# A change to a kernel

A Trainium2 kernel in raw Bass. Each change is traced through the code before it is run; then its result is given, and at the end why.

## The inputs

From the reference program:

~~~python
D_MODEL = 1024
BATCH = 1
SEQ = 512
DEPTH = 2
DEEPNORM_ALPHA = (2 * DEPTH) ** 0.25
DEEPNORM_BETA = (8 * DEPTH) ** -0.25
LN_EPS = 1e-5
CONV_CH = D_MODEL
CONV_WIDTH = 31
SSM_INNER = D_MODEL
SSM_HEAD_DIM = 64
SSM_HEADS = SSM_INNER // SSM_HEAD_DIM
SSM_GROUPS = 2
SSM_HPG = SSM_HEADS // SSM_GROUPS
SSM_STATE = 128
SSM_CONV = 4
SSM_CHUNK = 128
SSM_XBC = SSM_INNER + 2 * SSM_GROUPS * SSM_STATE
EVEN_IN = 2 * CONV_CH + SSM_INNER + SSM_XBC + SSM_HEADS
EVEN_MIX = CONV_CH + SSM_INNER
GLA_HEADS = 4
GLA_DK_TOTAL = D_MODEL // 2
GLA_DV_TOTAL = D_MODEL
GLA_DK = GLA_DK_TOTAL // GLA_HEADS
GLA_DV = GLA_DV_TOTAL // GLA_HEADS
GLA_RANK = 16
GLA_TAU = 16.0
GLA_CHUNK = 64
ODD_IN = 2 * GLA_DK_TOTAL + 2 * GLA_DV_TOTAL + GLA_RANK
MEM_LEN = 256
XA_HEADS = 4
XA_HEAD_DIM = D_MODEL // XA_HEADS
D_FF = 4 * D_MODEL
N_EVEN = (DEPTH + 1) // 2
N_ODD = DEPTH // 2
DEPTH_2 = 1
HEAD_DIM = 64
BLOCK = 128
RMS_EPS = 1e-6
SUBLN_EPS = 1e-5
A_HEADS = 4
B_HEADS = 8
B_KV_HEADS = 2
def setup_inputs(seed=0):
    out = dict(first_inputs(seed))
    for name, value in second_inputs(seed + 1).items():
        if name != "x":
            out[name + "_2"] = value
    return out
def setup_inputs(seed=0):
    import zlib
    import numpy as np
    out = dict(_drawn_inputs(seed))
    spreads = {}
    factors = {'even_conv_b': 8.0,
     'even_conv_ln_g': 8.0,
     'even_conv_ln_b': 8.0,
     'even_ssm_conv_b': 8.0,
     'even_d_skip': 8.0,
     'even_ssm_norm_g': 8.0,
     'odd_b_gate': 5.228,
     'odd_head_norm_g': 8.0,
     'b_forget_2': 8.0,
     'lambda_q1_2': 8.0,
     'lambda_k1_2': 6.87,
     'lambda_q2_2': 5.862,
     'lambda_k2_2': 4.373,
     'subln_gain_2': 4.721,
     'sinks_2': 6.835}
    for name, (base, spread) in spreads.items():
        noise = np.random.default_rng([zlib.crc32(name.encode()), seed]).standard_normal(out[name].shape)
        drawn = base * np.exp(spread * noise) if base else spread * noise
        out[name] = __import__('jax').numpy.asarray(drawn.astype(out[name].dtype))
    for name, factor in factors.items():
        out[name] = (out[name] * factor).astype(out[name].dtype)
    return out
~~~

## The kernel

This version passes the check below. Parts that the changes do not touch are left out, as marked.

~~~python
from contextlib import ExitStack
import concourse.bass as bass
from concourse import mybir
F32 = mybir.dt.float32
F32R = mybir.dt.float32r
ALU = mybir.AluOpType
ACT = mybir.ActivationFunctionType
AX = mybir.AxisListType
P = 128
T = 512
TT = T // P
D = 1024
# ... lines 13 to 18 left out
CONV_W = 31
SSM_W = 4
SH = 16
# ... lines 22 to 24 left out
MEM = 256
# ... lines 26 to 61 left out
    for hd in range(GH):
# ... lines 63 to 84 left out
PLAN = weight_plan()
# ... lines 86 to 93 left out
for _n, _p in enumerate(PLAN):
    if _n == FIRST_PANEL["xk0"]:
        CONV_CHUNK = _c
# ... lines 97 to 99 left out
ROW_PIECES, _r = [], 0
for _p in PLAN:
    ROW_PIECES.append(_r)
# ... lines 103 to 109 stand in the diff
    def tile(c):
        return [("bc", c, q) for q in range(4)] + [("cb", c), ("xs", c, 0), ("xs", c, 1), ("bt", c)]
    e += [("acs",)] + tile(0)
# ... lines 113 to 119 left out
    def ln(name):
        return [("turn", name, k) for k in range(KC)]
    def attention(i):
        out = units("x" + str(i), range(TT), 2, 2)
        return out + [("xpv", i, j) for j in range(KC)]
    def units(name, us, ns, nt, pv=False):
        us = list(us)
# ... lines 127 to 139 stand in the diff
    for hd in range(GH):
        e += [("gate", hd + 1)] if hd + 1 < GH else []
        for t in range(TT):
            e += [("gatt", hd, t), ("gkv", hd, t, 0)] + ([("gkv", hd, t, 1)] if t + 1 < TT else [])
            e += [("go", hd, t - 1)] if t else [("gt", hd - 1, j) for j in range(2)] if hd else []
        e += [("go", hd, TT - 1)]
        e += [("kend", hd + 1)] if hd + 1 < GH else [("gt", hd, j) for j in range(2)]
    e += ln("m1") + attention(1) + ln("a1")
# ... lines 148 to 155 stand in the diff
assert len(AUX) == len(AUX_PLAN)
# ... lines 157 to 163 stand in the diff
ROW_NORMS = ["m0", "a0", "f0", "m1", "a1", "f1"]
PARAMS = [(0, "ln_g", 48), (0, "ln_b", 48),
          (1, "even_conv_ln_g", 8), (1, "even_conv_ln_b", 8), (1, "even_conv_b", 8), (1, "even_ssm_conv_b", 12),
# ... lines 167 to 174 left out
def stage_end_chunk(name):
    last = max(n for n, p in enumerate(PLAN) if p[0] == name)
# ... lines 177 to 185 left out
def build(nc, w, out):
    with ExitStack() as ctx:
# ... lines 188 to 205 left out
        y_plain = shared("y_plain", [P, KC * T], F32, x_at + 3 * 4 * KC * T)
# ... lines 207 to 221 left out
        mxs = sb("mxs", [P, 3, 4])
        rs = sb("rs", [P, 3, 4])
        sm = sb("sm", [P, 20, SH])
# ... lines 225 to 238 left out
        aux_done = sem("aux_done")
# ... lines 240 to 252 left out
        S = {n: sem(n) for n in names}
# ... lines 254 to 265 left out
        U = area(0, KC, T + CONV_W - 1)
# ... lines 267 to 294 left out
        PR = area(8192, 2, XH * MEM)
# ... lines 296 to 304 left out
        GB = area(12288, T)
# ... lines 306 to 310 left out
        QK = area(0, KC, T)
        BV = area(4096, TT, T)
        BG = area(6144, TT, T)
# ... lines 314 to 319 left out
        YT = area(12288, TT, T)
        EX = area(14336, 2, 2, T)
        PT = area(16384, 2, T)
        GATE = h[:, :, :].rearrange("p a b -> p (a b)").rearrange("p (k n) -> p k n", n=T)
        NC = area(17408, T)
        RB = area(17408, 2 * P)
        R = area(17920, T)
# ... lines 327 to 333 stand in the diff
            return par[:, at:at + 1]
        def raw_value(n):
            return 16 * sum(2 if PLAN[m][4] == UP or PLAN[m][0] == "conv_in" else 4 if PLAN[m][1] == "w_in_2q" else 1
# ... lines 337 to 346 left out
        def wait_aux(eng, key):
            eng.wait_ge(aux_done, AUX[key] + 1)
            return paux[AUX[key] % AUX_BANKS]
        def chunk_read(eng, c):
            eng.wait_ge(chunk_free[c % GEMM_BANKS], c // GEMM_BANKS + 1)
        def aux_read(eng, *key):
            eng.wait_ge(aux_free[AUX[key] % AUX_BANKS], AUX[key] // AUX_BANKS + 1)
        def free_chunk(ins, c):
            ins.then_inc(chunk_free[c % GEMM_BANKS], 1)
        def free_aux(ins, key):
            ins.then_inc(aux_free[AUX[key] % AUX_BANKS], 1)
        @block.sync
        def _(sp):
            def load(n):
                stage, name, row, col, kind = PLAN[n]
# ... lines 362 to 401 left out
        def _(pool):
            steps = [0]
            def step(ins):
                steps[0] += 1
                ins.then_inc(pool_step, 1)
                pool.wait_ge(pool_step, steps[0])
# ... lines 408 to 427 left out
            def full_rows(n):
                name = ROW_NORMS[n]
                pool.wait_ge(gain_loaded, 32 * (n + 1))
                wait_aux(pool, ("turn", name, KC - 1))
# ... lines 432 to 458 left out
        def _(pe):
# ... lines 460 to 466 left out
            def next_aux(*key):
                a = at["aux"]
                assert AUX_PLAN[a] == key, (AUX_PLAN[a], key)
                if a >= AUX_BANKS:
                    pe.wait_ge(aux_free[a % AUX_BANKS], a // AUX_BANKS)
                at["aux"] += 1
                return paux[a % AUX_BANKS]
# ... lines 474 to 594 left out
            def turn(dst, src):
                return pe.transpose(dst, src, ident[0:src.shape[0], 0:src.shape[0]])
            def layer_sums(name, n):
                pe.wait_ge(S["sum_in"], KC * (n + 1))
                for i in range(2):
                    pe.matmul(next_aux("ln", name, i)[:, :], ones[:, :], CONV_SUM[:, i, :], start=True, stop=True)\
                      .then_inc(aux_done, 1)
            def turn_rows(name, src):
                n = ROW_NORMS.index("f1" if name == "rms" else name)
                dst = [next_aux("turn", name, k) for k in range(4)]
                for t in range(TT):
                    pe.wait_ge(row_xn, TT * n + t + 1)
                    for k in range(4):
                        ins = turn(dst[k][:, t * P:(t + 1) * P], src[:, t, k * P:(k + 1) * P])
                        if t == TT - 1:
                            ins.then_inc(aux_done, 1)
            def turn_column(name, src, k):
# ... lines 612 to 614 left out
                ins.then_inc(aux_done, 1)
# ... lines 616 to 631 left out
            def turned_memory():
                pe.wait_ge(S["mem_loaded"], 16)
                for e in range(4):
# ... lines 635 to 639 left out
                    ins.then_inc(aux_done, 1)
# ... lines 641 to 647 left out
            for k in range(KC):
# ... lines 649 to 651 left out
                ins.then_inc(aux_done, 1)
            gemm("conv_in", x_hi, x_lo, panels=1, ready=lambda k: aux_read(pe, "x", k))
            pe.wait_ge(S["par_loaded"], 16 * len(PARAMS))
            for g in range(4):
                turn(next_aux("par", g)[:, 0:PAR_ROWS[g]], par_in[0:PAR_ROWS[g], g, :]).then_inc(aux_done, 1)
            gemm("conv_in", x_hi, x_lo, panels=1)
            def small_rows(key, n, heads):
# ... lines 659 to 663 left out
                ins.then_inc(aux_done, 1)
# ... lines 665 to 670 left out
            ins.then_inc(aux_done, 1)
            def running_sums():
# ... lines 673 to 676 left out
                pe.matmul(dst[:, TT * SH:2 * TT * SH], ones[:, :], steps, start=True, stop=True)\
                  .then_inc(aux_done, 1)
            def sums_as_rows(c):
                for q in range(4):
# ... lines 681 to 684 left out
                    ins.then_inc(aux_done, 1)
# ... lines 686 to 705 left out
            def tile_operands(c):
# ... lines 707 to 714 left out
                ins.then_inc(aux_done, 1)
                for half in range(2):
# ... lines 717 to 719 left out
                    ins.then_inc(aux_done, 1)
# ... lines 721 to 723 left out
                ins.then_inc(aux_done, 1)
# ... lines 725 to 745 left out
            for c in range(TT):
# ... lines 747 to 751 left out
                for g in range(2):
# ... lines 753 to 756 left out
                    ins.then_inc(aux_done, 1)
                    if c:
                        pe.matmul(next_aux("yo", c, g)[:, :], XB[:, 10 + g, tok], ST[:, g, :], start=True, stop=True)\
                          .then_inc(aux_done, 1)
                memory_steps(1)
                if c + 1 < TT:
                    pe.wait_ge(S["xw_ready"], c + 1)
                    aux_read(pe, "bt", c)
                    for g in range(2):
                        pe.matmul(next_aux("st", c, g)[:, :], BT[:, g, :], XW[:, 8 * g:8 * g + 8, :],
                                  start=True, stop=True).then_inc(aux_done, 1)
# ... lines 768 to 772 left out
                for g in range(2):
# ... lines 774 to 776 left out
                    ins.then_inc(aux_done, 1)
# ... lines 778 to 785 left out
            def cross_attention(i):
# ... lines 787 to 791 left out
                def scores(t):
                    for e in range(2):
# ... lines 794 to 799 left out
                        ins.then_inc(aux_done, 1)
                scores(0)
                for t in range(TT):
                    if t + 1 < TT:
                        scores(t + 1)
                    pe.wait_ge(S["p_ready"], UNIT[(name, t)] + 1)
                    for m in range(2):
# ... lines 807 to 810 left out
                        ins.then_inc(aux_done, 1)
                aux_read(pe, name, "T", TT - 1, 1)
                for j in range(KC):
# ... lines 814 to 817 left out
                    ins.then_inc(aux_done, 1)
# ... lines 819 to 832 left out
            def gate(hd):
                pe.matmul(next_aux("gate", hd)[:, :], gate2[:, hd * P:(hd + 1) * P], GL[0:16, :],
                          start=True, stop=True).then_inc(aux_done, 1)
            def keys_to_end(hd):
# ... lines 837 to 840 left out
                ins.then_inc(aux_done, 1)
            def turned_head(hd):
                pe.wait_ge(S["o_ready"], hd + 1)
                for j in range(2):
# ... lines 845 to 847 left out
                    ins.then_inc(aux_done, 1)
# ... lines 849 to 863 left out
            def tile_products(hd, t):
                e, tok = hd % 2, slice(t * P, (t + 1) * P)
                pe.matmul(next_aux("gatt", hd, t)[:, 0:P], GENB[e][:, tok], GQ[:, hd, tok], start=True, stop=True)\
                  .then_inc(aux_done, 1)
# ... lines 868 to 870 left out
                for half in range(2 if t + 1 < TT else 1):
                    a, b = 64 * half, 64 * half + 64
                    pe.matmul(next_aux("gkv", hd, t, half)[:, 0:GV], GKT[e][a:b, t, :], GVV[a:b, e, t, :],
                              start=True, stop=True).then_inc(aux_done, 1)
            def tile_output(hd, t):
# ... lines 876 to 883 left out
                pe.matmul(dst[:, 0:GV], GQO[e][:, tok], GS[:, (2 * t + 1) % 4, :], start=False, stop=True)\
                  .then_inc(aux_done, 1)
# ... lines 886 to 912 left out
            def gate_products(b, upto):
                while at["gate"] < upto:
# ... lines 915 to 919 left out
                    ins = product3(at["dst"][:, :], w_hi[:, s % W_SLOTS, k, :], w_lo[:, s % W_SLOTS, k, :],
                                   x_hi[:, k, :], x_lo[:, k, :], k == 0, k == KC - 1)
# ... lines 922 to 947 stand in the diff
            def turned_output(name, b, n):
                pe.wait_ge(S["y_tm_ready"], n + 1)
                for j in range(4):
                    dst = next_aux(name, j)
                    for t in range(TT):
                        ins = turn(dst[:, t * P:(t + 1) * P], YT[:, t, j * P:(j + 1) * P])
                    ins.then_inc(aux_done, 1)
# ... lines 955 to 960 left out
            def scores_a(u):
                hd, t = u
                for m in range(2):
# ... lines 964 to 970 stand in the diff
                return ins
            def values_a(u, dst):
                hd, t = u
                e = UNIT[("A", u)] % 2
                for kt in range(t + 1):
                    ins = pe.matmul(dst[:, 0:P], PT[:, e, kt * P:(kt + 1) * P], BV[:, kt, hd * P:(hd + 1) * P],
                                    start=(kt == 0), stop=(kt == t))
                return ins
            units("a", [(hd, t) for hd in range(4) for t in range(TT)], scores_a, turns_a, values_a)
# ... lines 980 to 984 left out
            def scores_b(u):
                j, t = u
                for g in range(2):
                    a = 64 * g
                    lo_key = max(t - 1, 0) * P
# ... lines 990 to 996 stand in the diff
                        s = slice(g * 256 + kk * P, g * 256 + (kk + 1) * P)
                        ins = turn(dst[:, s], row[:, s])
                return ins
            def values_b(u, dst):
                j, t = u
                e = UNIT[("B", u)] % 2
                for g in range(2):
                    for kk in range(1 if t == 0 else 0, 2):
                        s = slice(g * 256 + kk * P, g * 256 + (kk + 1) * P)
                        ins = pe.matmul(dst[:, g * 64:(g + 1) * 64], PT[:, e, s],
# ... lines 1007 to 1016 left out
            for t in range(TT):
                ins = turn(dst[:, 8 * t:8 * t + 8], NC[0:8, t * P:(t + 1) * P])
            ins.then_inc(aux_done, 1)
# ... lines 1020 to 1022 left out
            dst = next_aux("cc")
            for t in range(TT):
                for s in range(t + 1):
                    ins = pe.matmul(dst[:, 8 * t:8 * t + 8], (triu if s == t else ones)[:, :], sm[:, s, 0:8],
# ... lines 1027 to 1047 stand in the diff
                for t in range(TT):
# ... lines 1049 to 1059 stand in the diff
            assert at["panel"] == NPANEL and at["aux"] == len(AUX_PLAN)
        @block.scalar
        def _(act):
            at = dict(step=0, split=0, gate=0, ln=0, sq=0)
            def step(ins):
                at["step"] += 1
                ins.then_inc(act_step, 1)
                act.wait_ge(act_step, at["step"])
            def split_chunk():
                s = at["split"]
                if s < 2 * NPANEL:
# ... lines 1071 to 1084 left out
                    if PLAN[n][4] in (RMA, RMB):
                        act.activation(piece(w_hi, s), raw_piece(n, s % 2), ACT.Copy).then_inc(w_hi_ready, 1)
                    else:
                        act.activation(w_hi[:, s % W_SLOTS, :, :],
                                       raw[:, n % RAW_SLOTS, :, (s % 2) * P:(s % 2 + 1) * P],
                                       ACT.Copy).then_inc(w_hi_ready, 1)
# ... lines 1091 to 1113 left out
            def normalised(dst, gain, bias, func=ACT.Identity, eps=0, rms=False, after=None, more=True,
# ... lines 1115 to 1121 left out
                act.activation(LN[:, 2, :], LN[:, 2, :], ACT.Exp, scale=-0.5).then_inc(S["ln_rstd"], 1)
# ... lines 1123 to 1138 left out
            def first_part(dst, src):
                return lambda k: act.activation(dst[:, k, :], src(k), ACT.Copy).then_inc(S["ln_hi"], 1)
# ... lines 1141 to 1145 left out
            def row_scale(name, t):
                act.wait_ge(row_var, TT * ROW_NORMS.index(name) + t + 1)
                step(act.activation(rstd[:, 1, t:t + 1], mean_var[:, t, 1:2], ACT.Ln, bias=cst[:, 0:1]))
                act.activation(rstd[:, 0, t:t + 1], rstd[:, 1, t:t + 1], ACT.Exp, scale=-0.5).then_inc(row_rstd, 1)
            def column(name, k):
                if name == "rms":
                    bank = wait_aux(act, ("turn", name, k))
                    operand_hi(x_hi[:, k, :], bank[:, :], x_hi_done, par_col("norm_gain_2", k))
                else:
                    aux_read(act, "turn", name, k)
                    act.activation(x_hi[:, k, :], XF[k % 2], ACT.Copy).then_inc(x_hi_done, 1)
# ... lines 1157 to 1229 left out
            for k in range(KC):
# ... lines 1231 to 1233 left out
                act.activation(x_hi[:, k, :], bank[:, :], ACT.Copy).then_inc(x_hi_done, 1)
# ... lines 1235 to 1240 left out
            def conv_first(f):
                if f == KC - 1:
                    bank = wait_chunk(act, CONV_CHUNK)
                    act.wait_ge(S["conv_sum"], f - 3)
                    free_chunk(act.activation(CV[:, f % 4, :], bank[:, :], ACT.Identity,
                                              bias=par_col("even_conv_b", f)), CONV_CHUNK)
# ... lines 1247 to 1250 left out
                act.activation(CV[:, f % 4, :], U[:, f, 0:T], ACT.Identity, scale=par_col("even_conv_w", f),
                               bias=par_col("even_conv_b", f)).then_inc(S["conv_first"], 1)
# ... lines 1253 to 1272 left out
            act.activation(row16[:, 1, :], row16[:, 1, :], ACT.Exp).then_inc(S["a_ready"], 1)
            act.wait_ge(S["dt_abs"], 1)
            step(act.activation(work[:, 17940:18004], work[:, 17940:18004], ACT.Exp, scale=-1.0))
            act.activation(work[:, 17940:18004], work[:, 17940:18004], ACT.Ln, bias=1.0).then_inc(S["dt_soft"], 1)
# ... lines 1277 to 1279 left out
            for j in range(XC):
# ... lines 1281 to 1288 left out
                act.activation(TMP[:, j % 2, :], XB[:, j, 0:T], ACT.Identity, scale=par_col("even_ssm_conv_w", j),
                               bias=par_col("even_ssm_conv_b", j)).then_inc(S["xbc_first"], 1)
# ... lines 1291 to 1330 left out
            def differences(c):
                act.wait_ge(S["seg_ready"], 1)
                for q in range(4):
                    bank = wait_aux(act, ("bc", c, q))
                    for j in range(4):
                        hd = 4 * q + j
                        ins = act.activation(M[:, hd, :], bank[:, j * P:(j + 1) * P], ACT.Relu, scale=-1.0,
                                             bias=sm[:, c, hd:hd + 1])
                    free_aux(ins, ("bc", c, q))
            def decays(c):
                aux_read(act, "bc", c, 3)
                act.activation(M, M, ACT.Exp, scale=-1.0).then_inc(S["decay_ready"], 1)
# ... lines 1343 to 1420 left out
            normalised(lambda k: U[:, k, CONV_W - 1:], lambda k: par_col("even_conv_ln_g", k),
                       lambda k: par_col("even_conv_ln_b", k), ACT.Silu,
                       after=first_part(y_hi, lambda k: U[:, k, CONV_W - 1:]),
# ... lines 1424 to 1435 left out
            def cross_attention(i):
# ... lines 1437 to 1443 left out
                def exps(t):
                    un = UNIT[(name, t)]
                    act.wait_ge(S["unit_max"], un + 1)
                    for hd in range(XH):
                        key = (name, "S", t, hd // 2)
                        ins = act.activation(PR[:, t % 2, hd * MEM:(hd + 1) * MEM],
                                             wait_aux(act, key)[:, (hd % 2) * MEM:(hd % 2 + 1) * MEM], ACT.Exp,
                                             bias=mxs[:, un % 2, hd:hd + 1], accum_out=rs[:, un % 2, hd:hd + 1])
# ... lines 1452 to 1510 left out
            def gate_log(hd):
# ... lines 1512 to 1514 left out
                act.activation(b, b, ACT.Ln, bias=1.0).then_inc(S["eb_ready"], 1)
            def gate_exps(hd):
# ... lines 1517 to 1520 left out
                for n in range(8):
                    ins = act.activation(GKT[e].rearrange("p a b -> p (a b)")[:, 64 * n:64 * n + 64],
                                         GB[:, 64 * n:64 * n + 64], ACT.Exp, scale=-1.0,
                                         bias=GB[:, 64 * n + 63:64 * n + 64])
# ... lines 1525 to 1537 left out
            def square_tile(hd, t):
                aux_read(act, "go", hd, t)
                step(act.activation(area(17920, GV), GY[:, t, :], ACT.Square,
                                    accum_out=sm[:, 8, TT * hd + t:TT * hd + t + 1]))
# ... lines 1542 to 1557 left out
            for hd in range(GH):
# ... lines 1559 to 1577 left out
                act.activation(sm[:, 9, cols], sm[:, 9, cols], ACT.Exp, scale=-0.5).then_inc(S["gla_rstd"], 1)
# ... lines 1579 to 1623 left out
            act.activation(lam[:, 0:2], lam[:, 0:2], ACT.Exp).then_inc(S["lam_ready"], 1)
            for n_, b in enumerate("abc"):
# ... lines 1626 to 1640 left out
                if b == "c":
                    bank = wait_aux(act, ("fc_rows",))
                    free_aux(act.activation(NC[0:8, :], bank[0:8, :], ACT.Copy), ("fc_rows",))
                for stage, dst, func in ((f"v_{b}", BV, ACT.Copy), (f"g_{b}", BG, ACT.Silu)):
                    if stage not in FIRST_PANEL:
                        continue
                    if stage == "g_c":
                        logs()
                        act.wait_ge(S["c_abs"], 1)
                        step(act.activation(sm[:, 12:14, :], sm[:, 12:14, :], ACT.Exp, scale=-1.0))
                        act.activation(sm[:, 12:14, :], sm[:, 12:14, :], ACT.Ln, bias=1.0).then_inc(S["c_soft"], 1)
                    for n in range(2):
                        split_to(FIRST_PANEL[stage] + n + 1)
                        for t2 in range(2):
                            c = stage_chunk(stage) + 2 * n + t2
                            bank = wait_chunk(act, c)
# ... lines 1657 to 1681 stand in the diff
                    aux_read(act, "A", "PV", us[n])
                    col = t * 4 + hd
                    act.activation(PT[:, UNIT[("A", us[n])] % 2, 0:P], YT[:, t, hd * P:(hd + 1) * P], ACT.Square,
                                   accum_out=sm[:, 8, col:col + 1]).then_inc(S["y_squared"], 1)
                    act.wait_ge(S["y_squared"], n + 1)
                first = FIRST_PANEL[f"gm_{b}"]
                def gate_rows(upto):
                    while at["gate"] < upto:
# ... lines 1690 to 1698 left out
                        free_chunk(act.activation(GATE[:, f, :], bank[:, :], ACT.Copy), c)
# ... lines 1700 to 1704 left out
                for u in us[:AHEAD[b]]:
                    exps(u)
                for n, u in enumerate(us):
                    if b == "a" and n:
# ... lines 1709 to 1721 stand in the diff
                if b == "a":
                    square_unit(len(us) - 1)
                    step(act.activation(sm[:, 9, :], sm[:, 8, :], ACT.Ln, bias=cst[:, 0:1], scale=1.0 / P))
                    act.activation(sm[:, 9, :], sm[:, 9, :], ACT.Exp, scale=-0.5).then_inc(S["ya_rstd"], 1)
                gate_rows(KC)
                for j in range(4):
                    bank = wait_aux(act, (B + "t", j))
# ... lines 1729 to 1741 left out
            for half in range(2):
                rows_split("w_o", half=half)
                for t in range(TT):
                    n = FIRST_PANEL["w_o"] + 2 * half + 1
                    chunk_read(act, CHUNK0[n] + t)
                    step(act.activation(SQUARES[:, 0:512], h[:, t, 512 * half:512 * half + 512], ACT.Square,
                                        accum_out=sm[:, half, t:t + 1]))
# ... lines 1749 to 1762 left out
        def _(dve):
            at = dict(step=0, split=0, prod=0, tap=0, ln=0, sq=0, hr=0, xh=0, yh=0, lh=0, ws=0)
            def step(ins):
                at["step"] += 1
                ins.then_inc(dve_step, 1)
                dve.wait_ge(dve_step, at["step"])
# ... lines 1769 to 1879 left out
            def columns(name, ks, beside=lambda k: None):
                r = (0 if name == "rms" else ROW_NORMS.index(name)) * KC
                def scaled(k):
                    bank = wait_aux(dve, ("turn", name, k))
# ... lines 1884 to 1909 left out
            def over(v, n):
                return v.unsqueeze(1).broadcast_to([P, n, v.shape[1]])
# ... lines 1912 to 1923 left out
            def taps(count):
                for _ in range(count):
# ... lines 1926 to 1931 left out
                    for f in (2 * p, 2 * p + 1):
# ... lines 1933 to 1935 left out
                        last = i == CONV_W - 1
# ... lines 1937 to 2126 left out
            def cross_attention(i):
# ... lines 2128 to 2130 left out
                def maxima(t):
                    e2 = UNIT[(name, t)] % 2
                    for e in range(2):
                        bank = wait_aux(dve, (name, "S", t, e))
                        ins = dve.tensor_reduce(mxs[:, e2, 2 * e:2 * e + 2],
                                                bank[:, :].rearrange("p (a b) -> p a b", b=MEM), AX.X, ALU.max,
                                                negate=True)
                    ins.then_inc(S["unit_max"], 1)
                maxima(0)
                for t in range(TT):
# ... lines 2141 to 2143 left out
                    pr = PR[:, t % 2, :].rearrange("p (a b) -> p a b", b=MEM)
                    dve.tensor_tensor(pr, pr, spread(rs[:, e2, :], MEM), ALU.mult).then_inc(S["p_ready"], 1)
# ... lines 2146 to 2296 left out
            dve.tensor_reduce(lam[:, 0:2], prod, AX.X, ALU.add).then_inc(S["lam_sum"], 1)
# ... lines 2298 to 2302 left out
            for n_, b in enumerate("abc"):
                B = b.upper()
                for stage in (f"qk_{b}", f"kv_{b}", f"v_{b}", f"g_{b}"):
                    if stage == "g_c":
                        bank = wait_aux(dve, ("fc",))
# ... lines 2308 to 2319 left out
                if b == "c":
                    bank = wait_aux(dve, ("cc",))
# ... lines 2322 to 2325 left out
                def maxima(u):
# ... lines 2327 to 2336 left out
                    elif b == "b":
                        row = unit_row(b, u)
                        off = P if t == 0 else 0
                        for g in range(2):
                            bank = wait_aux(dve, ("B", "S", u, g))
                            s = slice(g * 256 + off, (g + 1) * 256)
                            free_aux(dve.scalar_tensor_tensor(row[:, s], RB[:, off:256],
                                                              0.5 ** (hd + 4 * g + 1), bank[:, off:256],
                                                              ALU.mult, ALU.add), ("B", "S", u, g))
                        aux_read(dve, "B", "S", u, 1)
                        m = mxs[:, e, 0:2]
                        step(dve.tensor_reduce(m, row.rearrange("p (a b) -> p a b", a=2)[:, :, off:], AX.X, ALU.max))
# ... lines 2349 to 2362 stand in the diff
                    n = (u[1] + 1) * P
                    dve.wait_ge(S["unit_exp"], UNIT[(B, u)] - 2 * TT + 1)
                    if b == "a":
                        step(dve.reciprocal(rs[:, e, 2:4], rs[:, e, 0:2]))
                        step(dve.scalar_tensor_tensor(rs[:, e, 1:2], rs[:, e, 0:1], rs[:, e, 3:4], lam[:, 2:3],
                                                      ALU.mult, ALU.mult))
                        dve.scalar_tensor_tensor(EX[:, e, 0, 0:n], EX[:, e, 1, 0:n], rs[:, e, 1:2], EX[:, e, 0, 0:n],
                                                 ALU.mult, ALU.add).then_inc(S["p_ready"], 1)
                    elif b == "b":
# ... lines 2372 to 2378 stand in the diff
                    bank = wait_aux(dve, (B, "PV", u))
                    if b == "a":
                        ins = dve.tensor_scalar(YT[:, t, hd * P:(hd + 1) * P], bank[:, 0:P], rs[:, e, 2:3], None,
                                                ALU.mult)
                    elif b == "b":
                        for g in range(2):
                            s = slice(256 * g + 64 * hd, 256 * g + 64 * hd + 64)
# ... lines 2386 to 2394 stand in the diff
                        dve.engine_nop().then_inc(S["y_tm_ready"], 1)
                def gated(n):
                    hd, t = us[n]
                    s = slice(P * hd, P * hd + P)
                    dve.wait_ge(S["y_squared"], n + 1)
                    at["step"] += 1
# ... lines 2401 to 2425 stand in the diff
                    dve.wait_ge(dve_step, at["step"])
                    dve.wait_ge(S["ya_rstd"], 1)
                    rows = YT.rearrange("p t (h d) -> p t h d", d=P)
                    for t in range(TT):
                        ins = dve.tensor_tensor(rows[:, t], rows[:, t], spread(sm[:, 9, 4 * t:4 * t + 4], P), ALU.mult)
                    ins.then_inc(S["y_tm_ready"], 1)
                for j in range(4):
                    bank = wait_aux(dve, (B + "t", j))
                    free_aux(operand_lo(y_hi[:, j, :], y_lo[:, j, :], bank[:, :], y_hi_done, "yh",
# ... lines 2435 to 2484 left out
        elif n in ("ln_g", "ln_b", "final_gain_2"):
# ... lines 2486 to 2498 left out
~~~

## The check

Each version is built for the chip and then run in the instruction-level simulator with its race detector on. The run must end, and the outputs must be finite and agree with the reference within bounds. A version can fail by a data race, a semaphore race, a deadlock, NaN or inf, wrong values, a read of memory that it has not written, or a refusal by the build. The simulator fills memory that was never written with NaN and refuses most reads of bytes that still belong to an earlier tile.

## Change 1, to the kernel above

~~~diff
--- before.py
+++ after.py
@@ -103,7 +103,7 @@
     _r += {RMA: 2, RMB: 1}.get(_p[4], 0)
 def stage_chunk(name):
     return CHUNK0[FIRST_PANEL[name]]
-AHEAD = dict(a=1, b=2, c=2)
+AHEAD = dict(a=1, b=2, c=1)
 def aux_plan():
     e = [("x", k) for k in range(KC)] + [("par", i) for i in range(4)] + [("dt_rows",), ("dt",)]
     e += [("mem", j) for j in range(4)]
@@ -127,13 +127,13 @@
         ahead = AHEAD.get(name.lower(), 1)
         out = [(name, "S", u, j) for u in us[:ahead] for j in range(ns)]
         for n, u in enumerate(us):
-            if name == "C" and u[1] == 1 and u[0] + 1 < 8:
-                out += [("cb_c", u[0] + 1)]
             turns = [(name, "T", u, j) for j in range(nt)]
             scores = [(name, "S", us[n + ahead], j) for j in range(ns)] if n + ahead < len(us) else []
             out += turns + scores if ahead == 2 else scores + turns
             if pv:
                 out += [(name, "PV", u)]
+            if name == "C" and u[1] < 2 and u[0] + 1 < 4:
+                out += [("cb_c", 2 * u[0] + 2 + u[1])]
         return out
     e += ln("m0") + attention(0) + ln("a0") + ln("f0")
     e += [("glow",), ("gate", 0), ("kend", 0)]
@@ -148,8 +148,8 @@
     e += ln("rms")
     e += units("A", [(hd, t) for hd in range(4) for t in range(TT)], 2, 1, True) + [("At", j) for j in range(4)]
     e += units("B", [(hd, t) for hd in range(4) for t in range(TT)], 2, 1, True) + [("Bt", j) for j in range(4)]
-    e += [("fc_rows",), ("fc",), ("cc",), ("cb_c", 0)]
-    e += units("C", [(hd, t) for hd in range(8) for t in range(TT)], 1, 1, True) + [("Ct", j) for j in range(4)]
+    e += [("fc_rows",), ("fc",), ("cc",), ("cb_c", 0), ("cb_c", 1)]
+    e += units("C", [(pr, t) for pr in range(4) for t in range(TT)], 2, 2, True) + [("Ct", j) for j in range(4)]
     return e
 AUX_PLAN = aux_plan()
 AUX = {key: n for n, key in enumerate(AUX_PLAN)}
@@ -157,7 +157,7 @@
 UNITS = ([("x0", t) for t in range(TT)] + [("x1", t) for t in range(TT)]
          + [("A", (hd, t)) for hd in range(4) for t in range(TT)]
          + [("B", (hd, t)) for hd in range(4) for t in range(TT)]
-         + [("C", (hd, t)) for hd in range(8) for t in range(TT)])
+         + [("C", (pr, t)) for pr in range(4) for t in range(TT)])
 UNIT = {key: n for n, key in enumerate(UNITS)}
 def gate_steps(b, n, units):
     return KC + (KC * KC - (2 if b == "a" else 1) * KC) * (n + 1) // units
@@ -327,7 +327,10 @@
         def unit_slot(b, u):
             return UNIT[(b.upper(), u)] % (AHEAD[b] + 1)
         def unit_row(b, u):
-            return (EX[:, 0, 0, :], EX[:, 1, 0, :], EX[:, 0, 1, :] if b == "b" else NC)[unit_slot(b, u)]
+            return (EX[:, 0, 0, :], EX[:, 1, 0, :], EX[:, 0, 1, :])[unit_slot(b, u)]
+        KEY_SUMS = y_plain[:, 2048:4096].rearrange("p (a b) -> p a b", b=T)
+        def pair_weights(u, g):
+            return PT[:, g, :] if UNIT[("C", u)] % 2 == 0 else y_plain[:, T * g:T * g + T]
         def par_col(name, i=0):
             g, r = PAR_AT[name]
             at = sum(PAR_ROWS[:g]) + r + i
@@ -922,26 +925,29 @@
                     if k == KC - 1:
                         ins.then_inc(chunk_done, 1)
                     at["gate"] += 1
-            def units(b, us, scores, turns, values, before=lambda u: None):
+            def units(b, us, scores, turns, values, after=lambda u: None):
                 name = b.upper()
                 for u in us[:AHEAD[b]]:
                     scores(u)
                 gate_products(b, gate_steps(b, -1, len(us)))
                 for n, u in enumerate(us):
-                    before(u)
-                    if b == "a":
+                    if b != "b":
                         if n + 1 < len(us):
                             scores(us[n + 1])
                         gate_products(b, (gate_steps(b, n - 1, len(us)) + gate_steps(b, n, len(us))) // 2)
+                    if b == "a":
                         pe.wait_ge(S["p_ready"], UNIT[(name, u)] + 1)
                     else:
                         pe.wait_ge(S["unit_exp"], UNIT[(name, u)] - 2 * TT + 1)
-                    turns(u, next_aux(name, "T", u, 0)).then_inc(aux_done, 1)
-                    if b != "a" and n + 2 < len(us):
+                    for g in range(2 if b == "c" else 1):
+                        turns(u, next_aux(name, "T", u, g), g).then_inc(aux_done, 1)
+                    if b == "b" and n + 2 < len(us):
                         scores(us[n + 2])
                     gate_products(b, gate_steps(b, n, len(us)))
-                    aux_read(pe, name, "T", u, 0)
+                    for g in range(2 if b == "c" else 1):
+                        aux_read(pe, name, "T", u, g)
                     values(u, next_aux(name, "PV", u)).then_inc(aux_done, 1)
+                    after(u)
                 gate_products(b, KC * KC)
                 at["gate"] = 0
                 at["panel"] += 4
@@ -964,7 +970,7 @@
                     a = 64 * m
                     pe.matmul(next_aux("A", "S", u, m)[:, 0:(t + 1) * P], QK[a:a + 64, hd, t * P:(t + 1) * P],
                               QK[a:a + 64, 4 + hd, 0:(t + 1) * P], start=True, stop=True).then_inc(aux_done, 1)
-            def turns_a(u, dst):
+            def turns_a(u, dst, g):
                 e = UNIT[("A", u)] % 2
                 for kt in range(u[1] + 1):
                     ins = turn(dst[:, kt * P:(kt + 1) * P], EX[:, e, 0, kt * P:(kt + 1) * P])
@@ -990,7 +996,7 @@
                     off = P if t == 0 else 0
                     pe.matmul(next_aux("B", "S", u, g)[:, off:256], QK[a:a + 64, j, t * P:(t + 1) * P],
                               QK[a:a + 64, 4, lo_key:(t + 1) * P], start=True, stop=True).then_inc(aux_done, 1)
-            def turns_b(u, dst):
+            def turns_b(u, dst, _):
                 row = unit_row("b", u)
                 for g in range(2):
                     for kk in range(1 if u[1] == 0 else 0, 2):
@@ -1027,21 +1033,23 @@
                                     start=(s == 0), stop=(s == t))
             ins.then_inc(aux_done, 1)
             def scores_c(u):
-                hd, t = u
-                a = 64 * (hd % 2)
-                pe.matmul(next_aux("C", "S", u, 0)[:, 0:(t + 1) * P], QK[a:a + 64, hd // 2, t * P:(t + 1) * P],
-                          QK[a:a + 64, 4 + hd // 2, 0:(t + 1) * P], start=True, stop=True).then_inc(aux_done, 1)
-            def turns_c(u, dst):
-                row = unit_row("c", u)
+                pr, t = u
+                for g in range(2):
+                    a = 64 * g
+                    pe.matmul(next_aux("C", "S", u, g)[:, 0:(t + 1) * P], QK[a:a + 64, pr, t * P:(t + 1) * P],
+                              QK[a:a + 64, 4 + pr, 0:(t + 1) * P], start=True, stop=True).then_inc(aux_done, 1)
+            def turns_c(u, dst, g):
+                e = unit_slot("c", u)
                 for kt in range(u[1] + 1):
-                    ins = turn(dst[:, kt * P:(kt + 1) * P], row[:, kt * P:(kt + 1) * P])
+                    ins = turn(dst[:, kt * P:(kt + 1) * P], EX[:, e, g, kt * P:(kt + 1) * P])
                 return ins
             def values_c(u, dst):
-                hd, t = u
-                e = UNIT[("C", u)] % 2
-                for kt in range(t + 1):
-                    ins = pe.matmul(dst[:, 0:64], PT[:, e, kt * P:(kt + 1) * P], BV[:, kt, hd * 64:(hd + 1) * 64],
-                                    start=(kt == 0), stop=(kt == t))
+                pr, t = u
+                for g in range(2):
+                    s = slice((2 * pr + g) * 64, (2 * pr + g) * 64 + 64)
+                    for kt in range(t + 1):
+                        ins = pe.matmul(dst[:, 64 * g:64 * g + 64], pair_weights(u, g)[:, kt * P:(kt + 1) * P],
+                                        BV[:, kt, s], start=(kt == 0), stop=(kt == t))
                 return ins
             def key_sums(hd):
                 dst = next_aux("cb_c", hd)
@@ -1049,11 +1057,12 @@
                     ins = turn(dst[:, t * P:(t + 1) * P], sm[:, 4 + t, hd:hd + 1].broadcast_to([P, P]))
                 ins.then_inc(aux_done, 1)
             def next_key_sums(u):
-                if u[1] == 1 and u[0] + 1 < 8:
-                    key_sums(u[0] + 1)
+                if u[1] < 2 and u[0] + 1 < 4:
+                    key_sums(2 * u[0] + 2 + u[1])
             aux_read(pe, "cc")
             key_sums(0)
-            units("c", [(hd, t) for hd in range(8) for t in range(TT)], scores_c, turns_c, values_c, next_key_sums)
+            key_sums(1)
+            units("c", [(pr, t) for pr in range(4) for t in range(TT)], scores_c, turns_c, values_c, next_key_sums)
             turned_output("Ct", "c", 2)
             gemm_rows("w_o", x_hi, x_lo,
                       ready=lambda k: pe.wait_ge(x_ready, KC * 5 + UP_ORDER.index(k) + 1))
@@ -1657,25 +1666,22 @@
                             free_chunk(act.activation(dst[:, 2 * t2:2 * t2 + 2, n * PANEL:(n + 1) * PANEL],
                                                       bank[:, :].rearrange("p (t n) -> p t n", t=2), func), c)
                 logs()
-                us = [(hd, t) for hd in range(8 if b == "c" else 4) for t in range(TT)]
+                us = [(hd, t) for hd in range(4) for t in range(TT)]
                 B = b.upper()
                 def exps(u):
                     e = unit_slot(b, u)
                     hd, t = u
                     act.wait_ge(S["unit_max"], UNIT[(B, u)] + 1)
-                    if b == "a":
+                    if b != "b":
                         for m in range(2):
                             v = EX[:, e, m, 0:(t + 1) * P]
                             ins = act.activation(v, v, ACT.Exp, bias=mxs[:, e, m:m + 1], accum_out=rs[:, e, m:m + 1])
-                    elif b == "b":
+                    else:
                         for g in range(2):
                             v = unit_row(b, u)[:, g * 256 + (P if t == 0 else 0):(g + 1) * 256]
                             act.activation(v, v, ACT.Exp, bias=mxs[:, e, g:g + 1], accum_out=rs[:, e, g:g + 1])
                             ins = act.activation(rs[:, e, 2 + g:3 + g], row16[:, 1, hd + 4 * g:hd + 4 * g + 1],
                                                  ACT.Exp, bias=mxs[:, e, g:g + 1])
-                    else:
-                        v = unit_row(b, u)[:, 0:(t + 1) * P]
-                        ins = act.activation(v, v, ACT.Exp, bias=mxs[:, e, 0:1], accum_out=rs[:, e, 0:1])
                     ins.then_inc(S["unit_exp"], 1)
                 def square_unit(n):
                     hd, t = us[n]
@@ -1709,13 +1715,18 @@
                         square_unit(n - 1)
                     e = UNIT[(B, u)] % 2
                     bank = wait_aux(act, (B, "T", u, 0))
-                    if b == "b":
+                    if b == "c":
+                        free_aux(act.activation(pair_weights(u, 0)[:, 0:(u[1] + 1) * P], bank[:, 0:(u[1] + 1) * P],
+                                                ACT.Copy), (B, "T", u, 0))
+                        bank = wait_aux(act, (B, "T", u, 1))
+                        src, dst = bank[:, 0:(u[1] + 1) * P], pair_weights(u, 1)[:, 0:(u[1] + 1) * P]
+                    elif b == "b":
                         lo = P if u[1] == 0 else 0
                         src = bank[:, :].rearrange("p (g n) -> p g n", g=2)[:, :, lo:]
                         dst = PT[:, e, :].rearrange("p (g n) -> p g n", g=2)[:, :, lo:]
                     else:
                         src, dst = bank[:, 0:(u[1] + 1) * P], PT[:, e, 0:(u[1] + 1) * P]
-                    free_aux(act.activation(dst, src, ACT.Copy), (B, "T", u, 0))
+                    free_aux(act.activation(dst, src, ACT.Copy), (B, "T", u, 1 if b == "c" else 0))
                     if n + AHEAD[b] < len(us):
                         exps(us[n + AHEAD[b]])
                     gate_rows(gate_steps(b, n, len(us)) // KC)
@@ -2349,14 +2360,16 @@
                         step(dve.tensor_tensor(m, m, row16[:, 1, hd:hd + 5:4], ALU.max))
                         ins = dve.tensor_scalar(m, m, -1.0, None, ALU.mult)
                     else:
-                        row = unit_row(b, u)
-                        bank = wait_aux(dve, ("C", "S", u, 0))
-                        free_aux(dve.scalar_tensor_tensor(row[:, 0:n], EX[:, hd % 2, 1, 0:n],
-                                                          sm[:, 4 + t, hd:hd + 1], bank[:, 0:n], ALU.add, ALU.add),
-                                 ("C", "S", u, 0))
+                        for g in range(2):
+                            bank = wait_aux(dve, ("C", "S", u, g))
+                            free_aux(dve.scalar_tensor_tensor(EX[:, e, g, 0:n], KEY_SUMS[:, 2 * (hd % 2) + g, 0:n],
+                                                              sm[:, 4 + t, 2 * hd + g:2 * hd + g + 1], bank[:, 0:n],
+                                                              ALU.add, ALU.add), ("C", "S", u, g))
                         aux_read(dve, "C", "S", u, 0)
-                        step(dve.tensor_tensor(row[:, n - P:n], row[:, n - P:n], R[:, 0:P], ALU.add))
-                        ins = dve.tensor_reduce(mxs[:, e, 0:1], row[:, 0:n], AX.X, ALU.max, negate=True)
+                        aux_read(dve, "C", "S", u, 1)
+                        last = EX[:, e, :, n - P:n]
+                        step(dve.tensor_tensor(last, last, over(R[:, 0:P], 2), ALU.add))
+                        ins = dve.tensor_reduce(mxs[:, e, 0:2], EX[:, e, :, 0:n], AX.X, ALU.max, negate=True)
                     ins.then_inc(S["unit_max"], 1)
                 def weights(u):
                     e = unit_slot(b, u)
@@ -2372,7 +2385,7 @@
                         step(dve.tensor_tensor(rs[:, e, 0:2], rs[:, e, 0:2], rs[:, e, 2:4], ALU.add))
                         step(dve.reciprocal(rs[:, e, 2:4], rs[:, e, 0:2]))
                     else:
-                        step(dve.reciprocal(rs[:, e, 2:3], rs[:, e, 0:1]))
+                        step(dve.reciprocal(rs[:, e, 2:4], rs[:, e, 0:2]))
                 def values(u, last):
                     hd, t = u
                     e = unit_slot(b, u)
@@ -2386,9 +2399,10 @@
                             ins = dve.scalar_tensor_tensor(YT[:, t, s], bank[:, 64 * g:64 * g + 64],
                                                            rs[:, e, 2 + g:3 + g], BG[:, t, s], ALU.mult, ALU.mult)
                     else:
-                        s = slice(64 * hd, 64 * hd + 64)
-                        ins = dve.scalar_tensor_tensor(YT[:, t, s], bank[:, 0:64], rs[:, e, 2:3], BG[:, t, s],
-                                                       ALU.mult, ALU.mult)
+                        for g in range(2):
+                            s = slice(128 * hd + 64 * g, 128 * hd + 64 * g + 64)
+                            ins = dve.scalar_tensor_tensor(YT[:, t, s], bank[:, 64 * g:64 * g + 64],
+                                                           rs[:, e, 2 + g:3 + g], BG[:, t, s], ALU.mult, ALU.mult)
                     free_aux(ins, (B, "PV", u))
                     if last and b != "a":
                         aux_read(dve, B, "PV", u)
@@ -2401,25 +2415,29 @@
                     dve.tensor_tensor(YT[:, t, s], YT[:, t, s], BG[:, t, s], ALU.mult).then_inc(dve_step, 1)
                 def key_sums(hd):
                     bank = wait_aux(dve, ("cb_c", hd))
-                    free_aux(dve.tensor_scalar(EX[:, hd % 2, 1, :], bank[:, :], -1.0, None, ALU.mult), ("cb_c", hd))
+                    free_aux(dve.tensor_scalar(KEY_SUMS[:, hd % 4, :], bank[:, :], -1.0, None, ALU.mult), ("cb_c", hd))
                     aux_read(dve, "cb_c", hd)
-                us = [(hd, t) for hd in range(8 if b == "c" else 4) for t in range(TT)]
+                us = [(hd, t) for hd in range(4) for t in range(TT)]
                 split_chunks(2 * FIRST_PANEL[f"gm_{b}"] + W_SLOTS)
                 if b == "c":
                     key_sums(0)
+                    key_sums(1)
                 for u in us[:AHEAD[b]]:
                     maxima(u)
                 for n, u in enumerate(us):
-                    weights(u)
+                    if b != "c":
+                        weights(u)
                     if n + AHEAD[b] < len(us):
                         maxima(us[n + AHEAD[b]])
+                    if b == "c":
+                        weights(u)
                     if n:
                         split_chunks(2 * FIRST_PANEL[f"gm_{b}"] + W_SLOTS + gate_steps(b, n - 1, len(us)) // KC)
                     values(u, u == us[-1])
                     if b == "a" and n:
                         gated(n - 1)
-                    if b == "c" and u[1] == 1 and u[0] + 1 < 8:
-                        key_sums(u[0] + 1)
+                    if b == "c" and u[1] < 2 and u[0] + 1 < 4:
+                        key_sums(2 * u[0] + 2 + u[1])
                 split_chunks(2 * FIRST_PANEL[f"gm_{b}"] + W_SLOTS + KC - 1)
                 if b == "a":
                     gated(len(us) - 1)
~~~

### Trace

1. Hunks in order.
- `AHEAD` for c goes 2→1.
- `aux_plan`: `cb_c` moves after PV, two `cb_c` entries lead, and C units become (pr, t), with two S and two T each.
- `UNITS`: C has 16 entries.
- `unit_row` loses `NC`. `KEY_SUMS` and `pair_weights` are new, both on `y_plain` (`pair_weights` for odd units only).
- PE `units`: c takes the one-ahead order with two T banks, and `after` replaces `before`. `turns_a` and `turns_b` gain an argument.
- `scores_c`, `turns_c`, `values_c` and `next_key_sums` go by pair.
- ACT: `exps` and the T copies for c are doubled.
- DVE: `maxima`, `weights` and `values` go by pair, and `key_sums` writes to `KEY_SUMS`. The order becomes maxima(n+1), weights(n), values(n).

2. Does the plan match PE's calls? Plan for C: S(u0,0), S(u0,1); then per n: S(n+1,0), S(n+1,1), T(n,0), T(n,1), PV(n), optional cb.
- PE calls `scores(us[n + 1])`, which takes g=0,1, then `next_aux(name, "T", u, g)` for g=0,1, then PV, then `after(u)`.
- The cb condition `u[1] < 2 and u[0] + 1 < 4` with index `2*u[0]+2+u[1]` is the same in plan, PE and DVE. (0,0)→2, (0,1)→3, (2,1)→7, and none for pr=3.
- `key_sums(0)` and `key_sums(1)` come before units, as planned. At the last unit there are no scores in either place.
- For a, b and x the plan keeps its order. The assertion in `next_aux` holds.

3. Unit counters. x0, x1 take 0..7, A 8..23, B 24..39, C 40..55. C (0,0)=40 waits `unit_max` ≥ 41. Before it, 8+16+16=40 increments exist, and its own maxima adds one. `unit_exp` waits 40-8+1=33, after 32 from A and B. The last is 55: 56 and 48. `exps` increments once per unit, on the last `ins`. These agree.

4. Can PE, DVE and ACT wait in a circle? `AUX_BANKS` is on a left-out line, so distances 3 and 4 are tried.
- Distance 4: S(n+1,0) needs S(n,1), S(n+1,1) needs T(n-1,0), T(n,0) needs T(n-1,1), T(n,1) needs PV(n-1) and PV(n) needs S(n+1,0). A cb shifts one place: T(n,1) then needs the cb and T(n,0) needs PV(n-1).
- DVE frees PV(n-1) in `values`, then cb in `key_sums`, then S(n+1) in `maxima`, the last before `weights(n)`. None of these needs T(n).
- Distance 3: T(n,0) needs PV(n-1), T(n,1) needs S(n+1,0), PV(n) needs S(n+1,1). These close too.
- The DVE swap is needed: values(n) waits for PV(n), which may need S(n+1) freed, and maxima(n+1) is already done.
- ACT at n copies T(n,0) and frees it, copies T(n,1), then `exps(n+1)` waits for maxima(n+1), which needs only S(n+1), issued before T(n).
- Start: cb0, cb1, S(u0,0) and S(u0,1) need fc_rows, fc, cc or a cb freed. All come before DVE's first maxima in its order.

5. Gate products. With 16 units `gate_steps("c")` is 8+56(n+1)//16: 8, 11, 15, 18 ... 64.
- PE at n=0 runs to (8+11)//2=9 before the turns and to 11 after. At n=1 it runs to 13, then 15; at n=15 to 64.
- DVE has split up to base+W_SLOTS before unit 0, and at n adds `gate_steps(b, n-1)//KC`, which PE has passed before PV(n-1). At n=1 that is 11//8=1: the slot of gate chunk 0, finished at step 8.
- PE at n needs ceil(gs(n)/8) chunks, against W_SLOTS + gs(n-2)//8 already split. gs(n)-gs(n-2) is at most 7, so two slots suffice.
- ACT's `gate_rows(gs(n)//8)` waits for work PE issues no later than the gate products after T(n), which ACT has already consumed. The ACT split inside `gate_rows` is left out, but the calls now match b's count and a's placement. No cycle is shown.

6. EX slots. `unit_slot("c")` is UNIT%2: 40→0, 41→1, 55→1.
- maxima(n+1) writes EX[:, e], last used by unit n-1. Are the turns of n-1 finished? DVE's values(n-1) waited for `(B, "PV", u)`, and PE issued that after the turns. The Trainium skill says of TensorE that matmuls start and complete in program order.
- exps(n-1) is covered by `unit_exp` in weights(n-1). At n=0, slot 1 was last used by b, whose last PV DVE has consumed.
- The old key sums sat at EX[:, hd%2, 1], which the new g=1 scores would overwrite. They have moved to KEY_SUMS, so nothing collides.

7. DVE read-after-write, since the DRAIN does not make it safe.
- `key_sums` ends with `aux_read(dve, "cb_c", hd)`, a wait for its own write.
- Each score write carries `free_aux`, and `aux_read` for g=0 and for g=1 both stand before the mask add. The add is a `step`, so it is waited before the reduce. `aux_read` g=1 is a new line and is present.
- Reciprocal is a `step` before `values` reads rs[:, e, 2:4]; nothing writes that slot between.
- rs of slot e' is rewritten by DVE for n+1 only after values(n-1), with the `aux_read` and `step` waits of `maxima` between; mxs only after the `unit_exp` wait in weights(n-1); and ACT rewrites rs only after `unit_max`.

8. Key-sum indexing. Head 2pr+g goes to slot (2pr+g)%4 = 2(pr%2)+g, the index `maxima` reads. Head 2 is written after values(0,0), slot 2. First read is maxima(1,0) at n=3, after head 3 at n=1. Heads 4, 5 reuse slots 0, 1 at n=4, 5, when maxima for pair 0 ended at n=2. Closed.

9. `y_plain` storage. It has 8*512=4096 floats. KEY_SUMS takes 2048:4096 as 4×512, and odd pair weights take 0:512 and 512:1024. All are in bounds and disjoint.
- Who else holds these bytes? The offset `x_at + 3 * 4 * KC * T` suggests the fourth 16 KiB operand, `y_lo`; the declaration is left out. The b output uses `y_lo[:, j]`, j<4. Its product is on PE before `cb_c`, and DVE and ACT write y_plain only after PE aux completions that follow.
- After units c, DVE writes `y_lo` only after `("Ct", j)`, which PE issues after `y_tm_ready` and so after every PV. Gate products read x_hi, x_lo and the weight slots of w_hi and w_lo only. If the gated sum lived here it would fail; area 8192..12288 is free of printed c-stage names and could hold it, but that is unseen.

10. Pair weights reuse. Even units write PT[:, 0] and PT[:, 1], odd ones y_plain. Unit 42 overwrites PT after T(42), issued by PE after PV(40). PE reads after `aux_read` on both T banks, and only the 0:(t+1)P columns that were written. dtype is F32 like PT.

11. `values_c`. Heads g=0 and g=1 share a bank in disjoint columns. The second start clears the bits, not the data, and group 0 is already complete, so its sum stands. Scores for g=0,1 use row tiles 0 and 64 but separate banks, which avoids the row-tile collision. DVE reads 64g:64g+64 and writes YT at 128hd+64g, the same columns as BV's (2pr+g)*64.

12. Operands. `over(R[:, 0:P], 2)` gives [P,2,P] against EX[:, e, :, n-P:n]. The reduce of [P,2,n] goes into mxs[:, e, 0:2]. The stt has a single PSUM input. All start at partition 0, so no quadrant mismatch. Legal.

13. Weighing. Plan order, unit counts, slots and column ranges all agree. The riskiest new access is the write into `y_plain`. It is ordered by `wait_aux(dve, ("cb_c", hd))` and `wait_aux(act, (B, "T", u, 0))` against earlier PE reads, and by the Ct wait against later writes. The unseen alias is the remaining risk. The forecast is a pass.

Verdict before the run: it passes the check (chance of passing: 85 in 100).

### Result

The version passed the check. It also gave the right result on a Trainium2 chip.

## Why change 1 passed

A near version deadlocked:

~~~text
DeadlockException: Deadlock detected!
simulate(): machine quiescent with 40 timeline(s) still parked — deadlock:
  core 0 I-12673: parked on SemWait { wait: SyncWait { sync_type: semaphore, id: 112, ant_name: Some("aux_free2"), wait_mode: sem_ge_imm, wait_value: Some(101), wait_reg: None }, receive_overhead_ns: 29 }
  core 0 I-16522: parked on SemWait { wait: SyncWait { sync_type: semaphore, id: 109, ant_name: Some("aux_done"), wait_mode: sem_ge_imm, wait_value: Some(407), wait_reg: None }, receive_overhead_ns: 8 }
[cut]
~~~

From that version to this one (the hunks that bear on the fault; one other is left out):

~~~diff
--- before.py
+++ after.py
@@ -128,6 +128,4 @@
         out = [(name, "S", u, j) for u in us[:ahead] for j in range(ns)]
         for n, u in enumerate(us):
-            if name == "C" and u[1] == 1 and u[0] + 1 < 4:
-                out += [("cb_c", 2 * u[0] + 2), ("cb_c", 2 * u[0] + 3)]
             turns = [(name, "T", u, j) for j in range(nt)]
             scores = [(name, "S", us[n + ahead], j) for j in range(ns)] if n + ahead < len(us) else []
@@ -135,4 +133,6 @@
             if pv:
                 out += [(name, "PV", u)]
+            if name == "C" and u[1] < 2 and u[0] + 1 < 4:
+                out += [("cb_c", 2 * u[0] + 2 + u[1])]
         return out
     e += ln("m0") + attention(0) + ln("a0") + ln("f0")
@@ -932,5 +932,4 @@
                 gate_products(b, gate_steps(b, -1, len(us)))
                 for n, u in enumerate(us):
-                    before(u)
                     if b != "b":
                         if n + 1 < len(us):
@@ -949,4 +948,5 @@
                         aux_read(pe, name, "T", u, g)
                     values(u, next_aux(name, "PV", u)).then_inc(aux_done, 1)
+                    after(u)
                 gate_products(b, KC * KC)
                 at["gate"] = 0
@@ -1058,7 +1058,6 @@
                 ins.then_inc(aux_done, 1)
             def next_key_sums(u):
-                if u[1] == 1 and u[0] + 1 < 4:
-                    key_sums(2 * u[0] + 2)
-                    key_sums(2 * u[0] + 3)
+                if u[1] < 2 and u[0] + 1 < 4:
+                    key_sums(2 * u[0] + 2 + u[1])
             aux_read(pe, "cc")
             key_sums(0)
@@ -2438,7 +2437,6 @@
                     if b == "a" and n:
                         gated(n - 1)
-                    if b == "c" and u[1] == 1 and u[0] + 1 < 4:
-                        key_sums(2 * u[0] + 2)
-                        key_sums(2 * u[0] + 3)
+                    if b == "c" and u[1] < 2 and u[0] + 1 < 4:
+                        key_sums(2 * u[0] + 2 + u[1])
                 split_chunks(2 * FIRST_PANEL[f"gm_{b}"] + W_SLOTS + KC - 1)
                 if b == "a":
~~~

The easiest place to break was the ring of `AUX_BANKS` PSUM banks around `cb_c`. PE takes entry a only after `pe.wait_ge(aux_free[a % AUX_BANKS], a // AUX_BANKS)`, so every earlier tenant must be freed without needing a later entry. That rule is the code's.

The near run shows the break. With four banks, `aux_free2` ≥ 101 is PE taking entry 406, and `aux_done` ≥ 407 is a reader waiting for that same entry. The near plan ran PV(0), cb 2, cb 3, S(2,0), S(2,1), T(1,0). Entry 406 is therefore likely T(1,0), four after cb 2, and the reader likely ACT. DVE freed cb 2 only in `key_sums`, after `values` of unit 1. That needs PV(1), which PE issues after T(1,0), so the circle closes. The message does not name the keys, and the other parked timelines are cut.

Here plan, PE (`after(u)`) and DVE all place one `cb_c` right after the unit's PV. DVE frees it at the end of iteration n, before its next `maxima`. The next unit's T(·,1), four entries later, then finds the bank free. The version passed the simulator and gave the right result on a chip.

The trace in hindsight. The forecast was right. Step 4 decided it, with the order PV(n-1), cb, S(n+1) and "T(n,1) then needs the cb". The message fits four banks.

Step 4 has false words:
- "The DVE swap is needed": the old order, weights then maxima, also put maxima(n+1) before values(n), and weights(n) needs only exps(n).
- At the start it says "need fc_rows, fc, cc or a cb freed". With four banks `cb_c` 0 needs ("Bt", 3).
- "All come before DVE's first maxima in its order": ACT frees `fc_rows`.

Step 5 rested on the unprinted `W_SLOTS` and split bodies. Step 9 guessed that `y_plain` lies on `y_lo`. The pass leaves no harmful alias seen in these runs.

To carry over. When entries are added or moved in a shared ring of PSUM banks, check for each one that its reader frees it, in that reader's own program order, before waiting on anything PE issues after the entry that reuses the bank.
